# A change to a kernel

A Trainium2 kernel in raw Bass. Each change is traced through the code before it is run; then its result is given, and at the end why.

## The inputs

From the reference program:

~~~python
D_MODEL = 1024
BATCH = 1
SEQ = 1024
DEPTH = 1
DEC_BATCH = 8
DEC_SEQ = 1
PAST_LEN = 2048
PAGE_SIZE = 128
MLA_HEADS = 8
MLA_Q_RANK = 256
MLA_KV_RANK = 128
MLA_NOPE_DIM = 64
MLA_ROPE_DIM = 32
MLA_V_DIM = 64
MLA_LATENT = MLA_KV_RANK + MLA_ROPE_DIM
DIL_PATTERNS = ((128, 1), (512, 4), (2048, 16))
DIL_GROUP_HEADS = 4
DIL_HEADS = DIL_GROUP_HEADS * len(DIL_PATTERNS)
DIL_HEAD_DIM = 64
D_FF = 2816
ROPE_THETA = 10000.0
RMS_EPS = 1e-6
Q_BLOCK = 128
N_BRANCHES = 2
IN_SPLITS = (MLA_Q_RANK, MLA_KV_RANK, MLA_ROPE_DIM,
             DIL_HEADS * DIL_HEAD_DIM, DIL_HEADS * DIL_HEAD_DIM, DIL_HEADS * DIL_HEAD_DIM,
             N_BRANCHES * D_MODEL)
IN_COLS = sum(IN_SPLITS)
kernel_name = "mla_dilated_gated_macaron_step"
~~~

The reference program's inputs, by name, type and shape:

~~~text
x_prompt: float32 [1, 1024, 1024]
x_sample: float32 [8, 1, 1024]
cache_mla: float32 [1, 160, 128, 160]
cache_win0: float32 [1, 8, 128, 2, 4, 64]
cache_win1: float32 [1, 8, 512, 2, 4, 64]
cache_win2: float32 [1, 8, 2048, 2, 4, 64]
page_table: int32 [8, 16]
norm_ffn1: float32 [1, 1024]
ffn1_w_gate: float32 [1, 1024, 2816]
ffn1_w_up: float32 [1, 1024, 2816]
ffn1_w_down: float32 [1, 2816, 1024]
norm_mix: float32 [1, 1024]
w_in: float32 [1, 1024, 4768]
b_gate: float32 [1, 2048]
mla_q_norm: float32 [1, 256]
mla_kv_norm: float32 [1, 128]
mla_w_uq: float32 [1, 256, 768]
mla_w_uk: float32 [1, 128, 8, 64]
mla_w_uv: float32 [1, 128, 8, 64]
w_o_mla: float32 [1, 512, 1024]
w_o_dil: float32 [1, 256, 1024]
w_out: float32 [1, 1024, 1024]
norm_ffn2: float32 [1, 1024]
ffn2_w_gate: float32 [1, 1024, 2816]
ffn2_w_up: float32 [1, 1024, 2816]
ffn2_w_down: float32 [1, 2816, 1024]
norm_final: float32 [1024]
~~~

## The kernel

This version passes the check below. Parts that the changes do not touch are left out, as marked.

~~~python
from contextlib import ExitStack
import numpy as np
import concourse.bass as bass
from concourse import mybir
F32 = mybir.dt.float32
F32R = mybir.dt.float32r
BF16 = mybir.dt.bfloat16
U16 = mybir.dt.uint16
I32 = mybir.dt.int32
ALU = mybir.AluOpType
ACT = mybir.ActivationFunctionType
AX = mybir.AxisListType.X
P = 128
D = 1024
KD = D // P
SEQ = 1024
NS = 8
TOK = SEQ + NS
PAST = 2048
TILES = [(0, 352), (352, 352), (704, 328)]
NT = len(TILES)
# ... lines 22 to 28 left out
GH = 4
HD = 64
STRIDE = [1, 4, 8]
SLOT_HEAD = [0, 2, 1, 3]
MH = 8
NPG = PAST // P
LAT = 160
MSCALE = float(96 ** -0.5)
DSCALE = float(HD ** -0.5)
# ... lines 38 to 41 left out
U_GATE = U_V + 6
U_MIX = U_GATE + 16
# ... lines 44 to 47 left out
RAW = 2
UW = 1024
PW = 768
G_NORM = [0, 8, 16, 24]
G_Q, G_KV, G_BIAS = 32, 34, 35
N_GAIN = 51
# ... lines 54 to 59 left out
NREC = 8
class Tally:
    def __init__(self, sem):
        self.sem, self.k = sem, 0
# ... lines 64 to 67 left out
def build(nc, io):
    with ExitStack() as ctx:
        def sem(name):
            return ctx.enter_context(nc.semaphore(name))
        def sb(name, shape, dt=F32):
            return ctx.enter_context(nc.sbuf_tensor(name, shape, dt))
        rope_m = sb("rope_m", [P, TOK])
        gains = sb("gains", [P, N_GAIN])
        ident = sb("ident", [P, P])
        ones = sb("ones", [P, P])
        identb = sb("identb", [P, P], BF16)
        masks = sb("masks", [P, 3 * P], BF16)
# ... lines 80 to 82 left out
        pages = sb("pages", [1, NS * NPG], I32)
        bias_col = sb("bias_col", [P, 2])
        st_negm = sb("st_negm", [P, 8])
        st_max = sb("st_max", [P, 8])
        st_den = sb("st_den", [P, 8])
        st_rden = sb("st_rden", [P, 8])
        qs_all = sb("qs_all", [P, MH, NS])
        samp = sb("samp", [P, 4 * NG, NS])
        ckv_s = sb("ckv_s", [P, NS])
        kr_s = sb("kr_s", [32, NS])
# ... lines 93 to 97 left out
        def at(offset, name, shape, dt=F32):
            n = 4
            for s in shape[1:]:
                n *= s
            assert offset % 32 == 0 and offset + n <= ARENA, (name, offset, n)
            return nc.alloc_sbuf_tensor_at(name, shape, dt, offset=base + offset)
# ... lines 104 to 117 left out
        cq = at(66048, "cq", [P, 2, TOK])
        ckv = at(74304, "ckv", [P, TOK])
        kr = at(78432, "kr", [P, TOK])
# ... lines 121 to 125 left out
        rot = at(108160, "rot", [P, 2, TW])
        samp_nat = at(105344, "samp_nat", [NS, 4 * NG, P])
# ... lines 128 to 146 stand in the diff
        lt_hi = at(24576, "lt_hi", [P, 4, 512], F32R)
        lt_lo = at(32768, "lt_lo", [P, 4, 512], F32R)
        krm = at(40960, "krm", [96, 4, 512], F32R)
        kr_nat = at(49152, "kr_nat", [P, 2, NPG, 96])
# ... lines 151 to 164 left out
        dprobsT = at(32768, "dprobsT", [P, NPG, NS * MH])
# ... lines 166 to 194 left out
        ps = ctx.enter_context(nc.psum_tensor("ps", [P, 8, 512], F32))
# ... lines 196 to 203 left out
        split_done = sem("split_done")
# ... lines 205 to 221 left out
        proj_ready = sem("proj_ready")
        act_read = sem("act_read")
# ... lines 224 to 227 left out
        stored = [sem(f"stored{s}") for s in range(3)]
        v_ready = sem("v_ready")
        v_evac = sem("v_evac")
        v_stored = [sem(f"v_stored{s}") for s in range(2)]
# ... lines 232 to 238 left out
        snat_stored = sem("snat_stored")
        lat_stored = sem("lat_stored")
        pw_landed = sem("pw_landed")
        pw_hi_done = sem("pw_hi_done")
        pw_split = sem("pw_split")
# ... lines 244 to 257 stand in the diff
        probs_done = sem("probs_done")
        pT_ready = sem("pT_ready")
        pT_even = sem("pT_even")
# ... lines 261 to 268 stand in the diff
        x_kept = sem("x_kept")
        x_back = sem("x_back")
        latn_landed = [sem(f"latn_landed{s}") for s in range(NS // 2)]
# ... lines 272 to 317 left out
        def tile(t):
            return slice(TILES[t][0], TILES[t][0] + TILES[t][1])
# ... lines 320 to 343 left out
        def group_tile(g, n):
            s, per = STRIDE[g], SEQ // P // STRIDE[g]
            first = n // per + (n % per) * P * s
# ... lines 347 to 354 left out
            return 3 * (c - 4) + t + 1
# ... lines 356 to 368 stand in the diff
            return z.rearrange("p (b x) -> p b x", x=136)[:, :, 0:MH].rearrange("p b h -> p h b")
        DD_N, DD_T, DD_X, DD_P, DD_LAST = 8, 9, 10, 11, 12
        DD_PARTS = {DD_LAST: range(0, 3), DD_LAST + 2: range(3, 6), DD_LAST + 4: range(6, NS)}
        DD_S = [ps[0:32, 6, 256:384], ps[0:32, 6, 384:512], ps[0:32, 7, 256:384]]
        win_in = [io["cache_win0"], io["cache_win1"], io["cache_win2"]]
# ... lines 374 to 376 left out
        def _(sp):
# ... lines 378 to 402 left out
            for part in ((0, N2A), (N2A, N2)):
# ... lines 404 to 408 left out
                if part[0] == 0:
                    sp.wait_ge(down_evac, 2 + 24 * NPAIR)
                    sp.dma_start(io["x_mid"], x[:].rearrange("p m t -> p (m t)")).then_inc(x_kept, 16)
# ... lines 412 to 434 stand in the diff
                sp.dma_start(q_g[g % 2][:], io["q_T"][g].rearrange("c p t -> p c t")).then_inc(g_landed[g % 2], 16)
                sp.dma_start(k_g[g % 2][:], io["k_T"][g].rearrange("c p t -> p c t")).then_inc(g_landed[g % 2], 16)
                s = STRIDE[g]
                sp.dma_start(v_g[g % 2][:].rearrange("p (r b) c -> p r b c", r=s),
                             io["v_nat"][:, g * 256:(g + 1) * 256].rearrange("(b p r) c -> p r b c", p=P, r=s)
# ... lines 440 to 445 left out
            sp.wait_ge(snat_stored, 16 * 10)
            sp.wait_ge(latn_read, NS)
            for b in range(NS):
                sp.dma_start(q_b[:, b], io["q_nat"][b:b + 1].to_broadcast([P, NG * 256])).then_inc(kvd_landed[b], 16)
                for g, (w, d) in enumerate(GROUPS):
# ... lines 451 to 457 stand in the diff
            def load_records(g):
                for k in range(NREC):
                    sp.wait_ge(rec_stored[k], 16 * (3 if g == 2 else 2))
                sp.dma_start(recs[:, g], io["rec"][g].rearrange("(n p) c -> p n c", p=P)).then_inc(recs_landed, 16)
            for s, (g, n) in enumerate(GSTEPS):
# ... lines 463 to 491 left out
                                 io["gates"].rearrange("(a m) p t -> m p a t", a=2)[m][:, :, tile(t)]
# ... lines 493 to 524 left out
        def _(pool):
# ... lines 526 to 563 left out
            pool.wait_ge(x_kept, 16)
# ... lines 565 to 567 left out
            split_unit(n, n % RING, 16 * (n // RAW + 1), U_V, (w_hi[:, V_SLOT[3]], w_lo[:, V_SLOT[3]]))
# ... lines 569 to 590 stand in the diff
                pool.wait_ge(kvd_landed[b], 64)
                if b >= 2:
                    pool.wait_ge(dd_v, b - 1)
                nc.gpsimd.tensor_tensor(qk_d[:, b % 2], kv_d[:, :, b, 0:256],
                                        q_b[:, b].rearrange("p (g c) -> p g c", g=NG), ALU.mult).then_inc(dd_pool, 1)
# ... lines 596 to 601 left out
        def _(pe):
            mm = nc.tensor.matmul
            def mm3(out, wh, wl, xh, xl, start, stop):
                a = mm(out, wh, xh, start=start, stop=False)
                mm(out, wh, xl, start=False, stop=False)
                return a, mm(out, wl, xh, start=False, stop=stop)
# ... lines 608 to 760 left out
            A0 = n_act_read(15, 2)
            for i in range(4):
                for k in range(4):
# ... lines 764 to 853 stand in the diff
                if k == 0 and b % 2 == 0:
                    pe.wait_ge(latn_landed[b // 2], 16 * 2 * NPG)
                if k == 0:
                    pe.wait_ge(kr_packed, b + 1)
                if u >= 2:
# ... lines 859 to 868 stand in the diff
            pe.wait_ge(qs_kept, 10)
            for h in range(MH):
                last = mm(ps[:, 0, h * NS:(h + 1) * NS], wukT[:, h * P:(h + 1) * P], qs_all[0:64, h],
# ... lines 872 to 894 left out
            dm.by(nc.tensor.transpose(ps[0:NS, 7, 64:64 + P], ckv_s[:], ident[:]))
            pe.wait_ge(dm_v, 15)
            pe.wait_ge(dm_act, 8)
            for b in range(NS):
                out = ps[0:MH, b // 4, (b % 4) * P:(b % 4 + 1) * P]
# ... lines 900 to 906 stand in the diff
                last = nc.tensor.transpose(ps[:, 2, b * MH:(b + 1) * MH], olatT[:, b * P:(b + 1) * P],
                                           ident[0:MH, 0:MH])
# ... lines 909 to 977 left out
            def gvalues(s):
# ... lines 979 to 986 left out
                for j in range(GH):
                    h = SLOT_HEAD[j]
                    for k in range(2 if two else 1):
                        kt = n - 1 + k if two else n
                        last = mm(ps[:, 6 + s % 2, j * HD:(j + 1) * HD],
# ... lines 992 to 998 stand in the diff
                    gscores(s + 1)
# ... lines 1000 to 1074 left out
        def _(act):
# ... lines 1076 to 1225 left out
            act.dma_start(io["q_nat"].rearrange("b (g c) -> b g c", g=NG), nat[:, :, 0:256]).then_inc(snat_stored, 16)
            for g in range(NG):
                act.dma_start(win_out[g][:, GROUPS[g][0] - 1, 0].rearrange("b h e -> b (h e)"), nat[:, g, 256:512]
                              ).then_inc(snat_stored, 16)
# ... lines 1230 to 1242 stand in the diff
                        w = TILES[t][1]
                        act.wait_ge(proj_ready, 12 * i + (P0 + 3 * k + t + 1))
# ... lines 1245 to 1297 stand in the diff
            for k in range(3):
                da.by(A(by_sequence(z_rope[32 * k:32 * k + 32]), qs_all[64:96], ACT.Copy))
            da.by(A(q_rope[:].rearrange("p b h -> p h b"), qs_all[64:96], ACT.Copy))
# ... lines 1301 to 1307 left out
            da.by(A(dprobs[:], ps[0:64, 0:4, :].rearrange("p a c -> p (a c)"), ACT.Exp,
                    bias=s_stat[:, 3:4], scale=MSCALE, accum_out=s_stat[:, 4:5]))
# ... lines 1310 to 1317 left out
            def dsampled(s):
                if s == DD_X:
                    act.wait_ge(dd_v, N_DDX)
                    for g in range(NG):
                        dda.by(A(p_d[:, g], DD_S[g], ACT.Exp, bias=n_d[:, 5:6], scale=DSCALE,
                                 accum_out=n_d[:, 6 + g:7 + g]))
                    dda.by(A(n_d[:, 10:13], n_d[:, 0:3], ACT.Exp, bias=n_d[:, 5:6], scale=DSCALE,
                             accum_out=n_d[:, 9:10]))
            def gcopy_odd(s):
                two = prev_tile(*GSTEPS[s])
                act.wait_ge(gT_ready, 2 * s + 2)
# ... lines 1329 to 1335 stand in the diff
                w = 256 if two else P
                act.wait_ge(gneg_done, s + 1)
                for j in range(GH):
                    last = A(gprobs[:, s % 2, 256 * j:256 * j + w],
                             ps[:, 2 * (s % 2) + j // 2, 256 * (j % 2):256 * (j % 2) + w], ACT.Exp,
                             bias=rec[:, s % NREC, 256 + j:257 + j], scale=DSCALE,
                             accum_out=rec[:, s % NREC, 260 + j:261 + j])
# ... lines 1343 to 1361 left out
        def _(dve):
            V = nc.vector
            def reciprocal(q, t):
                dve.wait_ge(std_done, 3 * q + t + 1)
                V.reciprocal(rstd[:, tile(t)], rstd[:, tile(t)]).then_inc(r_done, 1)
# ... lines 1367 to 1506 left out
            for k in range(3):
# ... lines 1508 to 1569 stand in the diff
                                ALU.add).then_inc(q_zeroed, 1)
            V.tensor_copy(samp[64:96, 0:MH], qs_all[96:128]).then_inc(qs_kept, 1)
            dve.wait_ge(qs_kept, 9)
            V.tensor_tensor(qs_all[64:96], qs_all[64:96], samp[64:96, 0:MH], ALU.add).then_inc(qs_kept, 1)
# ... lines 1574 to 1713 left out
            for g in range(NG):
                last = V.tensor_tensor(wgt[:, g], dsum[:, 1], nm[g], ALU.subtract)
# ... lines 1716 to 1820 left out
    kr = np.concatenate([w_in[:, c_kr:c_q], w_in[:, c_kr + 16:c_q], w_in[:, c_kr:c_kr + 16],
                         np.zeros((D, 64), w_in.dtype)], axis=1)
    units.append(down_cols(kr, slice(0, P)))
    for g in range(NG):
        for c0 in (c_q, c_k):
# ... lines 1826 to 1834 left out
        cols = slice(m * P, m * P + P)
# ... lines 1836 to 1855 left out
        half = dim // 2
# ... lines 1857 to 1863 left out
    rope_m = np.concatenate([c, c, -s, s] * 2)
    i, j = np.arange(P)[:, None], np.arange(P)[None, :]
    seen = np.concatenate([j >= i, j <= i, (j <= i) & ((i - j) % 2 == 0)], axis=1)
    masks = np.where(seen, 0.0, -1e30)
# ... lines 1868 to 1903 left out
    io = {}
    for name, a in arrays.items():
        io[name] = nc.dram_tensor(f"in_{name}", a.shape, mybir.dt.from_np(a.dtype), kind="ExternalInput").ap()
    for name, shape in SCRATCH.items():
        io[name] = nc.dram_tensor(f"scratch_{name}", shape, F32, kind="Internal").ap()
    for name, shape in OUTPUTS.items():
        io[name] = nc.dram_tensor(f"out_{name}", shape, F32, kind="ExternalOutput").ap()
# ... lines 1911 to 1916 left out
    for g, (win, _) in enumerate(GROUPS):
# ... lines 1918 to 1926 left out
~~~

## The check

Each version is built for the chip and then run in the instruction-level simulator with its race detector on. The run must end, and the outputs must be finite and agree with the reference within bounds. A version can fail by a data race, a semaphore race, a deadlock, NaN or inf, wrong values, a read of memory that it has not written, or a refusal by the build. The simulator fills memory that was never written with NaN and refuses most reads of bytes that still belong to an earlier tile. The race detector takes semaphore waits and drains, with what follows from them, as order. Queue order serves between TensorE's matmuls and transposes, except in the row-tile case below; on another engine it does not order a compute instruction's write after an earlier compute instruction's read, whatever the distance. It also counts as data races, when nothing orders them, two engines on one PSUM bank and 32-partition quadrant, reads included; two matmuls from different row tiles of one tiling mode into one bank and quadrant; and two Pool instructions in which different Q7 cores both read or both write the same 16 partitions, the cores being counted from each operand's start partition. A wait on an engine's compute instruction covers its earlier compute instructions. Most reads of SBUF or PSUM bytes last written under another tensor's name are refused, padding included.

## Change 1, to the kernel above

~~~diff
--- before.py
+++ after.py
@@ -128,19 +128,19 @@
         rq = at(111488, "rq", [P, TOK])
         rope_c = at(115616, "rope_c", [P, TOK])
         rope_s = at(119744, "rope_s", [P, TOK])
-        cq_hi = at(0, "cq_hi", [P, 2, TOK], F32R)
-        cq_lo = at(8256, "cq_lo", [P, 2, TOK], F32R)
-        ckv_hi = at(16512, "ckv_hi", [P, TOK], F32R)
-        ckv_lo = at(20640, "ckv_lo", [P, TOK], F32R)
-        kT = [at(24768, "kT0", [P, TOK]), at(28896, "kT1", [P, TOK])]
-        pw_raw = at(33024, "pw_raw", [P, PW])
-        pw_hi = at(36096, "pw_hi", [P, PW], F32R)
-        pw_lo = at(39168, "pw_lo", [P, PW], F32R)
-        v_pair = at(42240, "v_pair", [P, 8, P])
-        probs = at(46336, "probs", [P, 2, 1024])
-        probsT = at(54528, "probsT", [P, 2, 1024])
-        qT = [at(66048, "qT0", [P, TOK]), at(70176, "qT1", [P, TOK])]
-        o_pair = at(74304, "o_pair", [P, 8, P])
+        cq_hi = at(131808, "cq_hi", [P, 2, TOK], F32R)
+        cq_lo = at(140064, "cq_lo", [P, 2, TOK], F32R)
+        ckv_hi = at(148320, "ckv_hi", [P, TOK], F32R)
+        ckv_lo = at(152448, "ckv_lo", [P, TOK], F32R)
+        pw_raw = at(115616, "pw_raw", [P, PW])
+        pw_hi = at(118688, "pw_hi", [P, PW], F32R)
+        pw_lo = at(121760, "pw_lo", [P, PW], F32R)
+        kT = [[at(66048 + 4096 * h, f"kT0{h}", [P, SEQ]) for h in range(2)],
+              [at(4096 * h, f"kT1{h}", [P, SEQ]) for h in range(2)]]
+        qT = [[at(8192 + 8256 * p + 4128 * h, f"qT{p}{h}", [P, TOK]) for h in range(2)] for p in range(2)]
+        v_pair = [at(24704, "v_pair0", [P, 8, P]), at(57472, "v_pair1", [P, 8, P])]
+        probsT = [at(28800, "probsT0", [P, 2, 6, 256]), at(41088, "probsT1", [P, 2, 8, 256])]
+        probs = [at(61568, "probs0", [P, 1024]), at(74304, "probs1", [P, 1024])]
         om_hi = at(82560, "om_hi", [P, 4, TOK], F32R)
         om_lo = at(99072, "om_lo", [P, 4, TOK], F32R)
         latn = at(115616, "latn", [P, NS * NPG, LAT])
@@ -244,14 +244,10 @@
         c_hi_done = sem("c_hi_done")
         c_ready = sem("c_ready")
         kT_rope = sem("kT_rope")
-        q_ready = sem("q_ready")
-        q_copied = sem("q_copied")
-        q_roped = sem("q_roped")
+        pj_ready = sem("pj_ready")
+        pj_act = sem("pj_act")
+        pj_dve = sem("pj_dve")
         qs_kept = sem("qs_kept")
-        k_ready = sem("k_ready")
-        k_copied = sem("k_copied")
-        vp_ready = sem("vp_ready")
-        vp_copied = sem("vp_copied")
         scores_ready = sem("scores_ready")
         max_done = sem("max_done")
         negmax_done = sem("negmax_done")
@@ -261,8 +257,7 @@
         pT_odd = sem("pT_odd")
         pv_ready = sem("pv_ready")
         rden_done = sem("rden_done")
-        o_kept = sem("o_kept")
-        oT_ready = sem("oT_ready")
+        p_scaled = sem("p_scaled")
         om_hi_done = sem("om_hi_done")
         om_done = sem("om_done")
         dec_landed = sem("dec_landed")
@@ -356,13 +351,39 @@
         N_VST = [4 + 2 * NG, 4]
         def n_rope_add(e):
             return 4 * (e // 3) + e % 3 + 1 + (e % 3 == 2)
-        STEPS = [(h, i) for h in range(2) for i in range(8)]
+        STEPS = [(h, n) for n in range(8) for h in range(2)]
         PT_GROUPS = []
-        for s, (h, i) in enumerate(STEPS):
-            for a in range(0, i + 1, 4):
-                PT_GROUPS.append((s, a, min(4, i + 1 - a)))
-        GROUP_OF = [[n for n, gr in enumerate(PT_GROUPS) if gr[0] == s] for s in range(16)]
+        for s, (h, n) in enumerate(STEPS):
+            for a in range(0, n + 1, 4):
+                PT_GROUPS.append((s, a, min(4, n + 1 - a)))
+        GROUP_OF = [[g for g, gr in enumerate(PT_GROUPS) if gr[0] == s] for s in range(16)]
         assert len(PT_GROUPS) == 24
+        N_MLA = 64
+        OM_MLA, OM_ALL = 16, 18
+        def pj_act_count(j):
+            return 9 * (j // 10) + min(j % 10 + 1, 9)
+        def pj_dve_count(j):
+            return 9 * (j // 10) + (8 if j % 10 == 8 else min(j % 10 + 1, 9))
+        def pT_done(k):
+            last = GROUP_OF[4 * (k % 4) + 3][-1] + 1
+            return 12 * (k // 4) + (last + 1) // 2, 12 * (k // 4) + last // 2
+        def filler(S):
+            i, s = divmod(S, 16)
+            j = None
+            first = 4 if i == 0 else 0
+            if i < 3 and first <= s < first + 10:
+                j = 10 * (i + 1) + s - first
+            pv = {5: (4 * i, (0, 1)), 9: (4 * i + 1, (0, 1)), 10: (4 * i + 1, (2, 3)), 13: (4 * i + 2, (0, 1)),
+                  14: (4 * i + 2, (2, 3)), 15: (4 * i + 2, (4, 5))}
+            if i > 0:
+                pv.update({1: (4 * i - 1, (0, 1, 2)), 2: (4 * i - 1, (3, 4, 5)), 3: (4 * i - 1, (6, 7))})
+            k, kbs = pv.get(s, (None, ()))
+            return j, k, kbs
+        def pv_ends(S):
+            _, k, kbs = filler(S)
+            return k if k is not None and kbs[-1] == 2 * (k % 4) + 1 else None
+        def latent_slot(b):
+            return (b + NS // 2) % NS
         GSTEPS = [(g, n) for g in range(NG) for n in range(8)]
         V_SLOT = [U_V % RING, (U_V + 1) % RING, (U_V + 2) % RING, (U_V + 3) % RING]
         def by_sequence(z):
@@ -412,23 +433,26 @@
             for n in range(4 * N2 + RAW, U_MIX):
                 sp.wait_ge(split_done, n - RAW + 1)
                 load_unit(n, n % RAW)
-            sp.wait_ge(proj_ready, 96)
-            sp.dma_start(pw_raw[:], io["pairw"][0]).then_inc(pw_landed, 16)
             sp.wait_ge(const_landed, 16 * N_CONST)
             sp.wait_ge(x_kept, 16)
             sp.wait_ge(rope_add, 4 * 12)
-            sp.wait_ge(split_done, U_MIX)
+            sp.wait_ge(v_ready, 9)
+            sp.dma_start(pw_raw[:], io["pairw"][0]).then_inc(pw_landed, 16)
+            sp.wait_ge(proj_ready, 96)
             for p in range(4):
-                with sp.Fori(0, 2 * NPG) as j:
-                    page = sp.value_load(pages[0:1, bass.ds(j + 2 * NPG * p, 1)], min_val=0,
-                                         max_val=io["cache_mla"].shape[1] - 1)
-                    sp.dma_start(latn[:, bass.ds(j + 2 * NPG * p, 1), :],
-                                 io["cache_mla"][0, bass.ds(page, 1)].rearrange("a p c -> p a c")
-                                 ).then_inc(latn_landed[p], 16)
                 if p < 3:
                     sp.wait_ge(pw_split, p + 1)
                     sp.dma_start(pw_raw[:], io["pairw"][p + 1]).then_inc(pw_landed, 16)
-            sp.wait_ge(om_done, 9)
+                if p == 2:
+                    sp.wait_ge(pj_ready, 40)
+                with sp.Fori(0, NPG) as j:
+                    for k in range(2):
+                        page = sp.value_load(pages[0:1, bass.ds(2 * j + (2 * NPG * p + k), 1)], min_val=0,
+                                             max_val=io["cache_mla"].shape[1] - 1)
+                        sp.dma_start(latn[:, bass.ds(2 * j + (NPG * latent_slot(2 * p) + k), 1), :],
+                                     io["cache_mla"][0, bass.ds(page, 1)].rearrange("a p c -> p a c")
+                                     ).then_inc(latn_landed[p], 16)
+            sp.wait_ge(om_done, OM_MLA)
             sp.dma_start(wukT[:], io["wukT"]).then_inc(dec_landed, 16)
             sp.dma_start(wuv[:], io["wuv"]).then_inc(dec_landed, 16)
             def load_group(g):
@@ -451,7 +475,7 @@
                     sp.dma_start(kv_d[:, g, b], win_in[g][b].rearrange("(i d) k h e -> d i (k h e)", d=d)[0]
                                  ).then_inc(kvd_landed[b], 16)
                 if b == 1:
-                    sp.wait_ge(om_done, 11)
+                    sp.wait_ge(om_done, OM_ALL)
                     for k, name in enumerate(("q_rows", "k_rows", "v_rows")):
                         sp.dma_start(u_d[:, k], io[name]).then_inc(qd_landed, 16)
                     load_group(1)
@@ -569,22 +593,23 @@
             split_units(U_GATE, U_MIX)
             assert U_GATE % RING == 0 and (U_V - 2) % RING == 0
             assert (U_PROJ + 2) % RING == 0 and U_MIX % RING == 0 and U_FFN2 % RING == 0
-            with pool.Fori(0, 4) as i:
+            for i in range(4):
                 pool.wait_ge(pw_landed, 16 * i + 16)
-                pool.wait_ge(vp_ready, 2 * i + 1)
+                if i > 0:
+                    pool.wait_ge(pj_ready, 10 * i)
                 nc.gpsimd.tensor_tensor(pw_hi[:], pw_raw[:], zero[:].to_broadcast([P, PW]),
                                         ALU.add).then_inc(pw_hi_done, 1)
                 pool.wait_ge(pw_hi_done, i + 1)
                 nc.gpsimd.tensor_tensor(pw_lo[:], pw_raw[:], pw_hi[:].bitcast(F32),
                                         ALU.subtract).then_inc(pw_split, 1)
-            pool.wait_ge(o_kept, 65)
+            pool.wait_ge(pv_ready, 16)
             for b in range(NS):
                 if b % 2 == 0:
                     pool.wait_ge(latn_landed[b // 2], 16 * 2 * NPG)
                 if b >= 2:
                     pool.wait_ge(lt_ready, 4 * (b - 1))
                 nc.gpsimd.tensor_tensor(kr_nat[:, b % 2].rearrange("p n (c f) -> p n c f", c=3),
-                                        latn[:, b * NPG:(b + 1) * NPG, P:LAT].unsqueeze(2).to_broadcast([P, NPG, 3, 32]),
+                                        latn[:, latent_slot(b) * NPG:(latent_slot(b) + 1) * NPG, P:LAT].unsqueeze(2).to_broadcast([P, NPG, 3, 32]),
                                         zero[:].unsqueeze(2).unsqueeze(3).to_broadcast([P, NPG, 3, 32]), ALU.add
                                         ).then_inc(kr_packed, 1)
             for b in range(NS):
@@ -764,90 +789,96 @@
                     def free(t, k=k, i=i):
                         pe.wait_ge(act_read, 12 * i + (A0 + 3 * (k - 2) + t + 1))
                     chunk(4 * i + (U_GATE + k), k, 3 * (k % 2), free, 1)
-            pe.sem_inc(vp_ready, 1)
-            pe.wait_ge(c_ready, 2)
-            for i in range(4):
-                pe.wait_ge(pw_split, i + 1)
-                for h in range(2):
-                    for t in range(NT):
-                        b = 3 * h + t
-                        if b == 0:
-                            pe.wait_ge(probs_done, 16 * i + 1)
-                        if b == 4:
-                            pe.wait_ge(om_done, 2 * i + 1)
-                        for k in range(2):
-                            cols = slice((2 * h + k) * P, (2 * h + k + 1) * P)
-                            _, last = mm3(ps[:, b, 0:TILES[t][1]], pw_hi[:, cols], pw_lo[:, cols],
-                                          cq_hi[:, k, tile(t)], cq_lo[:, k, tile(t)], k == 0, k == 1)
-                        last.then_inc(q_ready, 1)
-                pe.wait_ge(o_kept, 16 * i + 1)
-                pe.wait_ge(c_ready, 3)
-                for c in range(2):
-                    half = slice(512 * c, 512 * c + 512)
-                    _, last = mm3(ps[:, 6 + c, :], pw_hi[:, 512:640], pw_lo[:, 512:640],
+            pe.wait_ge(c_ready, 3)
+            def projection(j, bank):
+                i, e = divmod(j, 10)
+                if e == 0:
+                    pe.wait_ge(pw_split, i + 1)
+                if e < 2:
+                    half = slice(512 * e, 512 * e + 512)
+                    _, last = mm3(ps[:, bank, :], pw_hi[:, 512:640], pw_lo[:, 512:640],
                                   ckv_hi[:, half], ckv_lo[:, half], True, True)
-                    last.then_inc(k_ready, 1)
-                pe.wait_ge(k_copied, 4 * i + 4)
-                for n in range(8):
-                    out = ps[:, 6 + n // 4, (n % 4) * P:(n % 4 + 1) * P]
-                    cols = slice(n * P, n * P + P)
-                    mm(out, ckv_hi[:, cols], pw_hi[:, 640:768], start=True, stop=False)
-                    mm(out, ckv_lo[:, cols], pw_hi[:, 640:768], start=False, stop=False)
-                    last = mm(out, ckv_hi[:, cols], pw_lo[:, 640:768], start=False, stop=True)
-                    if n % 4 == 3:
-                        last.then_inc(vp_ready, 1)
-                pe.wait_ge(q_copied, 6 * i + 6)
-                pe.wait_ge(q_roped, 6 * i + 6)
-                pe.wait_ge(vp_copied, 2 * i + 2)
-                pe.wait_ge(kT_rope, 6)
-                def scores(s):
-                    h, n = STEPS[s]
-                    if s > 0:
-                        pe.wait_ge(probs_done, 16 * i + s)
-                    for a in range(0, n + 1, 4):
-                        w = min(4, n + 1 - a) * P
-                        bank = 2 * (s % 2) + a // 4
-                        diag = n < a + 4
-                        last = mm(ps[:, bank, 0:w], qT[h][:, n * P:(n + 1) * P], kT[h][:, a * P:a * P + w],
-                                  start=True, stop=not diag)
-                        if diag:
-                            last = mm(ps[:, bank, w - P:w], identb[:], masks[:, P:2 * P], start=False, stop=True)
-                    last.then_inc(scores_ready, 1)
-                def transposes(s):
-                    pe.wait_ge(probs_done, 16 * i + s + 2)
-                    for gr in GROUP_OF[s]:
-                        _, a, w = PT_GROUPS[gr]
-                        pe.wait_ge(pT_odd if gr % 2 else pT_even, 12 * i + gr // 2 + 1)
-                        for k in range(w):
-                            last = nc.tensor.transpose(ps[:, 4 + gr % 2, k * P:(k + 1) * P],
-                                                       probs[:, s % 2, (a + k) * P:(a + k + 1) * P], ident[:])
-                        last.then_inc(pT_ready, 1)
-                def values(s):
-                    h, n = STEPS[s]
-                    for gr in GROUP_OF[s]:
-                        pe.wait_ge(pT_odd if gr % 2 else pT_even, 12 * i + gr // 2 + 2)
-                    if s >= 2:
-                        pe.wait_ge(o_kept, 16 * i + s)
-                    for k in range(n + 1):
-                        last = mm(ps[:, 6 + s % 2, 0:HD], probsT[:, s % 2, k * P:(k + 1) * P],
-                                  v_pair[:, k, h * HD:(h + 1) * HD], start=k == 0, stop=k == n)
+                elif e < 8:
+                    h, t = divmod(e - 2, NT)
+                    for k in range(2):
+                        cols = slice((2 * h + k) * P, (2 * h + k + 1) * P)
+                        _, last = mm3(ps[:, bank, 0:TILES[t][1]], pw_hi[:, cols], pw_lo[:, cols],
+                                      cq_hi[:, k, tile(t)], cq_lo[:, k, tile(t)], k == 0, k == 1)
+                else:
+                    for n in range(4):
+                        out = ps[:, bank, n * P:(n + 1) * P]
+                        cols = slice((4 * (e - 8) + n) * P, (4 * (e - 8) + n + 1) * P)
+                        mm(out, ckv_hi[:, cols], pw_hi[:, 640:768], start=True, stop=False)
+                        mm(out, ckv_lo[:, cols], pw_hi[:, 640:768], start=False, stop=False)
+                        last = mm(out, ckv_hi[:, cols], pw_lo[:, 640:768], start=False, stop=True)
+                last.then_inc(pj_ready, 1)
+            def scores(S):
+                i, s = divmod(S, 16)
+                h, n = STEPS[s]
+                if S >= 2:
+                    pe.wait_ge(probs_done, S - 1)
+                if s == 0:
+                    pe.wait_ge(pj_act, pj_act_count(10 * i + 7))
+                    pe.wait_ge(pj_dve, pj_dve_count(10 * i + 7))
+                    pe.wait_ge(kT_rope, 4 if i == 0 else 10)
+                for a in range(0, n + 1, 4):
+                    w = min(4, n + 1 - a) * P
+                    bank = 2 * (S % 2) + a // 4
+                    diag = n < a + 4
+                    last = mm(ps[:, bank, 0:w], qT[i % 2][h][:, n * P:(n + 1) * P], kT[i % 2][h][:, a * P:a * P + w],
+                              start=True, stop=not diag)
+                    if diag:
+                        last = mm(ps[:, bank, w - P:w], identb[:], masks[:, P:2 * P], start=False, stop=True)
+                last.then_inc(scores_ready, 1)
+            def transposes(S):
+                i, s = divmod(S, 16)
+                pe.wait_ge(p_scaled, S + 1)
+                for gr in GROUP_OF[s]:
+                    _, a, w = PT_GROUPS[gr]
+                    if 24 * i + gr >= 2:
+                        pe.wait_ge(pT_odd if gr % 2 else pT_even, 12 * i + gr // 2)
+                    for k in range(w):
+                        last = nc.tensor.transpose(ps[:, 4 + gr % 2, k * P:(k + 1) * P],
+                                                   probs[S % 2][:, (a + k) * P:(a + k + 1) * P], ident[:])
+                    last.then_inc(pT_ready, 1)
+            def values(k, kbs):
+                i, g = divmod(k, 4)
+                if kbs[0] == 0:
+                    even, odd = pT_done(k)
+                    pe.wait_ge(pT_even, even)
+                    pe.wait_ge(pT_odd, odd)
+                    pe.wait_ge(pj_act, pj_act_count(10 * i + 9))
+                    pe.wait_ge(pj_dve, pj_dve_count(10 * i + 9))
+                    if k >= 2:
+                        pe.wait_ge(om_done, k - 1)
+                for kb in kbs:
+                    c0 = P if kb == 2 * g + 1 else 0
+                    for h in range(2):
+                        last = mm(ps[h * HD:(h + 1) * HD, 6, (k % 2) * 256 + c0:(k % 2) * 256 + 256],
+                                  v_pair[i % 2][:, kb, h * HD:(h + 1) * HD], probsT[k % 2][:, h, kb, c0:256],
+                                  start=kb == 0, stop=kb == 2 * g + 1, skip_group_check=True)
+                if kbs[-1] == 2 * g + 1:
                     last.then_inc(pv_ready, 1)
-                scores(0)
-                for s in range(16):
-                    if s < 15:
-                        scores(s + 1)
-                    if s > 0:
-                        values(s - 1)
-                    transposes(s)
-                values(15)
-                pe.wait_ge(o_kept, 16 * i + 17)
-                pe.wait_ge(pT_even, 12 * i + 13)
-                pe.wait_ge(pT_odd, 12 * i + 13)
-                for n in range(8):
-                    last = nc.tensor.transpose(ps[:, 4 + n // 4, (n % 4) * P:(n % 4 + 1) * P], o_pair[:, n],
-                                               ident[:])
-                    if n % 4 == 3:
-                        last.then_inc(oT_ready, 1)
+            for j in range(10):
+                if 2 <= j < 8:
+                    pe.wait_ge(act_read, A0 + 42 + (j - 2) + 1)
+                if j == 8:
+                    pe.wait_ge(pj_act, pj_act_count(1))
+                    pe.wait_ge(pj_dve, pj_dve_count(1))
+                projection(j, 6 + j if j < 2 else j - 2)
+            scores(0)
+            for S in range(N_MLA):
+                if S < N_MLA - 1:
+                    scores(S + 1)
+                j, k, kbs = filler(S)
+                if j is not None:
+                    pe.wait_ge(pj_act, pj_act_count(j - 1))
+                    pe.wait_ge(pj_dve, pj_dve_count(j - 1))
+                    projection(j, 7)
+                if k is not None:
+                    values(k, kbs)
+                transposes(S)
+            values(15, range(8))
             dm = Tally(dm_pe)
             def latents_T(u):
                 b, k = divmod(u, 4)
@@ -859,10 +890,10 @@
                     pe.wait_ge(lt_lo_done, 2 * (u - 1))
                 for j in range(4):
                     page = 4 * k + j
-                    nc.tensor.transpose(ps[:, 4 + u % 2, j * P:(j + 1) * P], latn[:, b * NPG + page, 0:P], ident[:])
+                    nc.tensor.transpose(ps[:, 4 + u % 2, j * P:(j + 1) * P], latn[:, latent_slot(b) * NPG + page, 0:P], ident[:])
                     last = nc.tensor.transpose(ps[0:96, 6 + u % 2, j * P:(j + 1) * P], kr_nat[:, b % 2, page], ident[:])
                 last.then_inc(lt_ready, 1)
-            pe.wait_ge(om_done, 9)
+            pe.wait_ge(om_done, OM_MLA)
             latents_T(0)
             latents_T(1)
             pe.wait_ge(dec_landed, 32)
@@ -900,7 +931,7 @@
                 heads = slice(b * MH, (b + 1) * MH)
                 mm(out, s_newT[:, heads], ckv_nat[:], start=True, stop=False)
                 for j in range(NPG):
-                    last = mm(out, dprobsT[:, j, heads], latn[:, b * NPG + j, 0:P], start=False, stop=j == NPG - 1)
+                    last = mm(out, dprobsT[:, j, heads], latn[:, latent_slot(b) * NPG + j, 0:P], start=False, stop=j == NPG - 1)
                 last.then_inc(latn_read, 1)
             pe.wait_ge(dm_v, 16)
             for b in range(NS):
@@ -992,7 +1023,7 @@
                                   gprobsT[:, s % 2, 256 * j + k * P:256 * j + k * P + P],
                                   v_g[g % 2][:, kt, h * HD:(h + 1) * HD], start=k == 0, stop=k == (1 if two else 0))
                 last.then_inc(go_ready, 1)
-            pe.wait_ge(om_done, 11)
+            pe.wait_ge(om_done, OM_ALL)
             gscores(0)
             for s in range(24):
                 if s < 23:
@@ -1230,13 +1261,25 @@
                 for name, c in (("q_rows", 0), ("k_rows", 256)):
                     act.dma_start(io[name].rearrange("(b h) (g e) -> b g h e", h=GH, g=NG)[:, g],
                                   nat[:, g, c:c + 256].rearrange("b (h e) -> b h e", h=GH)).then_inc(snat_stored, 16)
+            act.wait_ge(x_kept, 16)
+            for k in range(2):
+                A(cq_hi[:, k], cq[:, k], ACT.Copy).then_inc(c_hi_done, 1)
+            A(ckv_hi[:], ckv[:], ACT.Copy).then_inc(c_hi_done, 1)
+            act.wait_ge(c_ready, 2)
+            def rope_rows(par, h, r):
+                A(kT[par][h][r:r + 32], kr[64:96, 0:SEQ], ACT.Copy).then_inc(kT_rope, 1)
+            for h in range(2):
+                for r in (64, 96):
+                    rope_rows(0, h, r)
+            A(ckv_s[:], ckv[:, SEQ:TOK], ACT.Copy).then_inc(kT_rope, 1)
+            A(kr_s[:], kr[64:96, SEQ:TOK], ACT.Copy).then_inc(kT_rope, 1)
             P0 = 3 * N_CHUNK
             A0 = n_act_read(15, 2)
-            with act.Fori(0, 4) as i:
+            for i in range(4):
                 for k in range(4):
                     slot = 1 + k % 2
                     act.wait_ge(stored[slot], 32 * i + (64 + 16 * (k // 2)))
-                    A(bias_col[:, k % 2:k % 2 + 1], gains[:, bass.ds(4 * i + (G_BIAS + k), 1)], ACT.Copy
+                    A(bias_col[:, k % 2:k % 2 + 1], gains[:, G_BIAS + 4 * i + k:G_BIAS + 4 * i + k + 1], ACT.Copy
                       ).then_inc(bias_ready, 1)
                     act.wait_ge(bias_ready, 4 * i + (k + 1))
                     for t in range(NT):
@@ -1245,53 +1288,74 @@
                         A(stage[:, slot, tile(t)], ps[:, 3 * (k % 2) + t, 0:w], ACT.Sigmoid,
                           bias=bias_col[:, k % 2:k % 2 + 1]).then_inc(act_read, 1)
                     act.wait_ge(act_read, 12 * i + (A0 + 3 * k + 3))
-                    act.dma_start(io["gates"][bass.ds(4 * i + k, 1)].rearrange("a p t -> p (a t)"),
+                    act.dma_start(io["gates"][4 * i + k],
                                   stage[:, slot]).then_inc(stored[slot], 16)
-            act.wait_ge(proj_ready, 96)
-            for k in range(2):
-                A(cq_hi[:, k], cq[:, k], ACT.Copy).then_inc(c_hi_done, 1)
-            A(ckv_hi[:], ckv[:], ACT.Copy).then_inc(c_hi_done, 1)
-            for h in range(2):
-                for r in (64, 96):
-                    A(kT[h][r:r + 32, 0:SEQ], kr[64:96, 0:SEQ], ACT.Copy).then_inc(kT_rope, 1)
-            A(ckv_s[:], ckv[:, SEQ:TOK], ACT.Copy).then_inc(kT_rope, 1)
-            A(kr_s[:], kr[64:96, SEQ:TOK], ACT.Copy).then_inc(kT_rope, 1)
-            for s in (probs_done, pT_odd):
-                act.sem_inc(s, 1)
-            act.wait_ge(stored[1], 64 + 16 * 8)
-            act.wait_ge(stored[2], 64 + 16 * 8)
+            def projected(j):
+                i, e = divmod(j, 10)
+                if e == 9:
+                    return
+                bank = (7 if i > 0 else 6 + e if e < 2 else 6 if e == 8 else e - 2)
+                act.wait_ge(pj_ready, j + 1)
+                if e < 2:
+                    A(kT[i % 2][0][0:64, 512 * e:512 * e + 512], ps[0:64, bank, :], ACT.Copy).then_inc(pj_act, 1)
+                elif e < 8:
+                    h, t = divmod(e - 2, NT)
+                    A(qT[i % 2][h][0:64, tile(t)], ps[0:64, bank, 0:TILES[t][1]], ACT.Copy).then_inc(pj_act, 1)
+                else:
+                    A(v_pair[i % 2][:, 0:4], ps[:, bank, :].rearrange("p (n e) -> p n e", n=4), ACT.Copy
+                      ).then_inc(pj_act, 1)
+            def exponential(S):
+                h, n = STEPS[S % 16]
+                w = (n + 1) * P
+                act.wait_ge(negmax_done, S + 1)
+                if S >= 2:
+                    act.wait_ge(pT_ready, 24 * ((S - 2) // 16) + GROUP_OF[(S - 2) % 16][-1] + 1)
+                A(probs[S % 2][:, 0:w], ps[:, 2 * (S % 2):2 * (S % 2) + 2, :].rearrange("p a c -> p (a c)")[:, 0:w],
+                  ACT.Exp, bias=st_negm[:, S % 8:S % 8 + 1], scale=MSCALE,
+                  accum_out=st_den[:, S % 8:S % 8 + 1]).then_inc(probs_done, 1)
+            def copy_odd(S):
+                i, s = divmod(S, 16)
+                h, n = STEPS[s]
+                k = 4 * i + n // 2
+                for gr in GROUP_OF[s]:
+                    if gr % 2:
+                        _, a, w = PT_GROUPS[gr]
+                        act.wait_ge(pT_ready, 24 * i + gr + 1)
+                        if k >= 2:
+                            act.wait_ge(pv_ready, k - 1)
+                        A(probsT[k % 2][:, h, a:a + w, (n % 2) * P:(n % 2) * P + P],
+                          ps[:, 5, 0:w * P].rearrange("p (k c) -> p k c", k=w), ACT.Copy).then_inc(pT_odd, 1)
+            def keep_om(k):
+                i, g = divmod(k, 4)
+                if k == 0:
+                    act.wait_ge(stored[1], 64 + 16 * 8)
+                    act.wait_ge(stored[2], 64 + 16 * 8)
+                    act.wait_ge(snat_stored, 160)
+                    for s in range(2):
+                        act.wait_ge(v_stored[s], 16 * N_VST[s])
+                act.wait_ge(pv_ready, k + 1)
+                A(om_hi[:, i, g * 256:(g + 1) * 256], ps[:, 6, (k % 2) * 256:(k % 2) * 256 + 256], ACT.Copy
+                  ).then_inc(om_hi_done, 1)
+            for j in range(9):
+                projected(j)
             act.wait_ge(lat_stored, 32)
-            act.wait_ge(snat_stored, 160)
-            for s in range(2):
-                act.wait_ge(v_stored[s], 16 * N_VST[s])
-            with act.Fori(0, 4) as i:
-                for h in range(2):
-                    for t in range(NT):
-                        act.wait_ge(q_ready, 6 * i + (3 * h + t + 1))
-                        A(qT[h][0:64, tile(t)], ps[0:64, 3 * h + t, 0:TILES[t][1]], ACT.Copy).then_inc(q_copied, 1)
-                for c in range(2):
-                    act.wait_ge(k_ready, 2 * i + (c + 1))
-                    A(kT[0][0:64, 512 * c:512 * c + 512], ps[0:64, 6 + c, :], ACT.Copy).then_inc(k_copied, 1)
-                act.wait_ge(vp_ready, 2 * i + 2)
-                A(v_pair[:, 0:4], ps[:, 6, :].rearrange("p (n e) -> p n e", n=4), ACT.Copy).then_inc(vp_copied, 1)
-                def copy_odd(s):
-                    for gr in GROUP_OF[s]:
-                        if gr % 2:
-                            _, a, w = PT_GROUPS[gr]
-                            act.wait_ge(pT_ready, 24 * i + (gr + 1))
-                            A(probsT[:, s % 2, a * P:(a + w) * P], ps[:, 5, 0:w * P], ACT.Copy).then_inc(pT_odd, 1)
-                for s in range(16):
-                    h, n = STEPS[s]
-                    act.wait_ge(negmax_done, 16 * i + (s + 1))
-                    w = (n + 1) * P
-                    A(probs[:, s % 2, 0:w], ps[:, 2 * (s % 2):2 * (s % 2) + 2, :].rearrange("p a c -> p (a c)")[:, 0:w],
-                      ACT.Exp, bias=st_negm[:, s % 8:s % 8 + 1], scale=MSCALE,
-                      accum_out=st_den[:, s % 8:s % 8 + 1]).then_inc(probs_done, 1)
-                    if s > 0:
-                        copy_odd(s - 1)
-                copy_odd(15)
+            exponential(0)
+            for S in range(N_MLA):
+                if S > 0:
+                    copy_odd(S - 1)
+                if S < N_MLA - 1:
+                    exponential(S + 1)
+                j, _, _ = filler(S)
+                if j is not None:
+                    projected(j)
+                if pv_ends(S) is not None:
+                    keep_om(pv_ends(S))
+                if S < 4:
+                    rope_rows(1, S // 2, 64 + 32 * (S % 2))
+            copy_odd(N_MLA - 1)
+            keep_om(15)
             da = Tally(dm_act)
-            act.wait_ge(om_done, 9)
+            act.wait_ge(om_done, OM_MLA)
             A(z_rope[:], zero[0:96].to_broadcast([96, NS * 136]), ACT.Copy).then_inc(q_zeroed, 1)
             act.wait_ge(qs_kept, 10)
             act.wait_ge(q_zeroed, 3)
@@ -1329,7 +1393,7 @@
                 w = 256 if two else P
                 A(gprobsT[:, s % 2, 512:1024].rearrange("p (j c) -> p j c", j=2)[:, :, 0:w],
                   ps[:, 5, :].rearrange("p (j c) -> p j c", j=2)[:, :, 0:w], ACT.Copy).then_inc(gT_odd, 1)
-            act.wait_ge(om_done, 11)
+            act.wait_ge(om_done, OM_ALL)
             for s in range(24):
                 dsampled(s)
                 two = prev_tile(*GSTEPS[s])
@@ -1508,62 +1572,78 @@
                 dve.wait_ge(c_hi_done, k + 1)
                 src, hi, lo = ((cq[:, k], cq_hi[:, k], cq_lo[:, k]) if k < 2 else (ckv[:], ckv_hi[:], ckv_lo[:]))
                 V.tensor_tensor(lo, src, hi.bitcast(F32), ALU.subtract).then_inc(c_ready, 1)
-            for s in (pT_even, o_kept, om_done):
-                dve.sem_inc(s, 1)
-            with dve.Fori(0, 4) as i:
-                for h in range(2):
-                    for t in range(NT):
-                        dve.wait_ge(q_ready, 6 * i + (3 * h + t + 1))
-                        V.tensor_tensor(qT[h][64:128, tile(t)], ps[64:128, 3 * h + t, 0:TILES[t][1]],
-                                        rope_m[64:128, tile(t)], ALU.mult).then_inc(q_roped, 1)
-                    dve.wait_ge(q_copied, 6 * i + (3 * h + 3))
-                    dve.wait_ge(q_roped, 6 * i + (3 * h + 3))
-                    V.tensor_copy(qs_all[:, bass.ds(2 * i + h, 1), :],
-                                  qT[h][:, SEQ:TOK].rearrange("p (a b) -> p a b", a=1)).then_inc(qs_kept, 1)
-                for c in range(2):
-                    dve.wait_ge(k_ready, 2 * i + (c + 1))
-                    V.tensor_copy(kT[1][0:64, 512 * c:512 * c + 512], ps[64:128, 6 + c, :]).then_inc(k_copied, 1)
-                dve.wait_ge(vp_ready, 2 * i + 3)
-                V.tensor_copy(v_pair[:, 4:8], ps[:, 7, :]).then_inc(vp_copied, 1)
-                def row_max(s):
-                    h, n = STEPS[s]
-                    w = (n + 1) * P
-                    dve.wait_ge(scores_ready, 16 * i + (s + 1))
-                    V.tensor_reduce(st_max[:, s % 8:s % 8 + 1],
-                                    ps[:, 2 * (s % 2):2 * (s % 2) + 2, :].rearrange("p a c -> p (a c)")[:, 0:w],
-                                    axis=AX, op=ALU.max).then_inc(max_done, 1)
-                    dve.wait_ge(max_done, 16 * i + (s + 1))
-                    V.tensor_scalar(st_negm[:, s % 8:s % 8 + 1], st_max[:, s % 8:s % 8 + 1], -MSCALE, None, ALU.mult
-                                    ).then_inc(negmax_done, 1)
-                def keep_o(s):
-                    h, n = STEPS[s]
-                    dve.wait_ge(pv_ready, 16 * i + (s + 1))
-                    V.reciprocal(st_rden[:, s % 8:s % 8 + 1], st_den[:, s % 8:s % 8 + 1]).then_inc(rden_done, 1)
-                    dve.wait_ge(rden_done, 16 * i + (s + 1))
-                    V.tensor_scalar(o_pair[:, n, h * HD:(h + 1) * HD], ps[:, 6 + s % 2, 0:HD],
-                                    st_rden[:, s % 8:s % 8 + 1], None, ALU.mult).then_inc(o_kept, 1)
-                def copy_even(s):
-                    for gr in GROUP_OF[s]:
-                        if gr % 2 == 0:
-                            _, a, w = PT_GROUPS[gr]
-                            dve.wait_ge(pT_ready, 24 * i + (gr + 1))
-                            V.tensor_copy(probsT[:, s % 2, a * P:(a + w) * P], ps[:, 4, 0:w * P]).then_inc(pT_even, 1)
-                row_max(0)
-                for s in range(16):
-                    if s < 15:
-                        row_max(s + 1)
-                    if s > 0:
-                        keep_o(s - 1)
-                    copy_even(s)
-                keep_o(15)
-                for c in range(2):
-                    half = slice(512 * c, 512 * c + 512)
-                    dve.wait_ge(oT_ready, 2 * i + (c + 1))
-                    V.tensor_scalar(om_hi[:, bass.ds(i, 1), half], ps[:, 4 + c:5 + c, :], 1.0, None, ALU.mult
-                                    ).then_inc(om_hi_done, 1)
-                    dve.wait_ge(om_hi_done, 2 * i + (c + 1))
-                    V.tensor_tensor(om_lo[:, bass.ds(i, 1), half], ps[:, 4 + c:5 + c, :],
-                                    om_hi[:, bass.ds(i, 1), half].bitcast(F32), ALU.subtract).then_inc(om_done, 1)
+            def projected(j):
+                i, e = divmod(j, 10)
+                if e == 8:
+                    return
+                bank = (7 if i > 0 else 6 + e if e < 2 else 7 if e == 9 else e - 2)
+                dve.wait_ge(pj_ready, j + 1)
+                if e < 2:
+                    V.tensor_copy(kT[i % 2][1][0:64, 512 * e:512 * e + 512], ps[64:128, bank, :]).then_inc(pj_dve, 1)
+                elif e < 8:
+                    h, t = divmod(e - 2, NT)
+                    V.tensor_tensor(qT[i % 2][h][64:128, tile(t)], ps[64:128, bank, 0:TILES[t][1]],
+                                    rope_m[64:128, tile(t)], ALU.mult).then_inc(pj_dve, 1)
+                    if t == NT - 1:
+                        dve.wait_ge(pj_act, pj_act_count(j))
+                        dve.wait_ge(pj_dve, pj_dve_count(j))
+                        V.tensor_copy(qs_all[:, 2 * i + h], qT[i % 2][h][:, SEQ:TOK]).then_inc(qs_kept, 1)
+                else:
+                    V.tensor_copy(v_pair[i % 2][:, 4:8], ps[:, bank, :].rearrange("p (n e) -> p n e", n=4)
+                                  ).then_inc(pj_dve, 1)
+            def row_max(S):
+                h, n = STEPS[S % 16]
+                w = (n + 1) * P
+                dve.wait_ge(scores_ready, S + 1)
+                V.tensor_reduce(st_max[:, S % 8:S % 8 + 1],
+                                ps[:, 2 * (S % 2):2 * (S % 2) + 2, :].rearrange("p a c -> p (a c)")[:, 0:w],
+                                axis=AX, op=ALU.max).then_inc(max_done, 1)
+                dve.wait_ge(max_done, S + 1)
+                V.tensor_scalar(st_negm[:, S % 8:S % 8 + 1], st_max[:, S % 8:S % 8 + 1], -MSCALE, None, ALU.mult
+                                ).then_inc(negmax_done, 1)
+            def scale(S):
+                h, n = STEPS[S % 16]
+                w = (n + 1) * P
+                dve.wait_ge(probs_done, S + 1)
+                V.reciprocal(st_rden[:, S % 8:S % 8 + 1], st_den[:, S % 8:S % 8 + 1]).then_inc(rden_done, 1)
+                dve.wait_ge(rden_done, S + 1)
+                V.tensor_scalar(probs[S % 2][:, 0:w], probs[S % 2][:, 0:w], st_rden[:, S % 8:S % 8 + 1], None, ALU.mult
+                                ).then_inc(p_scaled, 1)
+            def copy_even(S):
+                i, s = divmod(S, 16)
+                h, n = STEPS[s]
+                k = 4 * i + n // 2
+                for gr in GROUP_OF[s]:
+                    if gr % 2 == 0:
+                        _, a, w = PT_GROUPS[gr]
+                        dve.wait_ge(pT_ready, 24 * i + gr + 1)
+                        if k >= 2:
+                            dve.wait_ge(pv_ready, k - 1)
+                        V.tensor_copy(probsT[k % 2][:, h, a:a + w, (n % 2) * P:(n % 2) * P + P],
+                                      ps[:, 4, 0:w * P].rearrange("p (k c) -> p k c", k=w)).then_inc(pT_even, 1)
+            def om_lower(k):
+                i, g = divmod(k, 4)
+                cols = slice(g * 256, (g + 1) * 256)
+                dve.wait_ge(om_hi_done, k + 1)
+                V.tensor_tensor(om_lo[:, i, cols], ps[:, 6, (k % 2) * 256:(k % 2) * 256 + 256],
+                                om_hi[:, i, cols].bitcast(F32), ALU.subtract).then_inc(om_done, 1)
+            for j in range(10):
+                projected(j)
+                if j == 7:
+                    row_max(0)
+            for S in range(N_MLA):
+                if S > 0:
+                    copy_even(S - 1)
+                scale(S)
+                if S < N_MLA - 1:
+                    row_max(S + 1)
+                j, _, _ = filler(S)
+                if j is not None:
+                    projected(j)
+                if pv_ends(S) is not None:
+                    om_lower(pv_ends(S))
+            copy_even(N_MLA - 1)
+            om_lower(15)
             dv = Tally(dm_v)
             for z in (z_hi, z_lo):
                 V.tensor_tensor(z[:], zero[:].to_broadcast([P, NS * 136]), zero[:].to_broadcast([P, NS * 136]),
~~~

### Trace

1. Hunks in order.
- Arena: cq_hi..ckv_lo go to 131808..156576 and pw_* to 115616..124832. kT, qT, v_pair, probsT and probs are doubled.
- Semaphores: pj_ready, pj_act, pj_dve and p_scaled replace nine names.
- Helpers: STEPS becomes n-major; filler and latent_slot are new.
- SP: pw_raw loads earlier, latent pages are permuted, and om_done 9/11 becomes 16/18.
- Pool: waits pj_ready and pv_ready.
- PE: projections use bank 7, PV writes bank 6 transposed.
- ACT: cq_hi, ckv_hi and rope rows come before the gates; keep_om is new.
- DVE: scale works in place on probs; om_lower is new.

2. Space. kT1 is 0..8192 and the four qT run 8192..24704. v_pair0 ends at 28800, probsT0 (12288 bytes) at 41088, probsT1 (16384) at 57472, v_pair1 at 61568, probs0 at 65664. kT0 is 66048..74240 over cq (to 74304). probs1 is 74304..78400 over ckv[0:1024]; kr at 78432 and ckv[1024:1032] at 78400 stay whole. No live pair overlaps.

3. Does kT0 overwrite cq too early? The rope rows follow `act.wait_ge(c_ready, 2)`. DVE's first two subtractions, which read cq, are then done, and they waited on c_hi_done 1 and 2, so ACT's own reads of cq are ordered as well. That wait also covers earlier DVE work on kr. Rows 0:64 come after pj_ready, which follows `pe.wait_ge(c_ready, 3)`.

4. cq_hi at 131808 is written after `x_kept` 16. The arena lines for x and the weight ring are left out, so the old occupant cannot be confirmed. For pw_raw over rope_c, SP waits rope_add 48, x_kept and v_ready 9. The low buffers lie where earlier activations probably lived; their first writers come after the gates (proj_ready 96 in ACT, pj_ready in DVE).

5. Latents against cq_hi and pw. latent_slot(0)=4, so p=0 begins at 115616+64*640=156576, exactly the end of ckv_lo. p=1 covers 177056..197536. p=2 goes to slot 0 at 115616, after `pj_ready, 40`. Projection 30 needed pw_split 4, so Pool's last read of pw_raw and PE's reads of pw and cq are over. Pages 2j+k over 16 trips cover 32 pages, and latn_landed reaches 512. All three printed readers use latent_slot(b), and Pool's packing and PE's latents_T wait for landed[b//2]. The dropped split_done U_MIX is implied by proj_ready 96 if each chunk waits for its split, which is unseen; pw_split 1 also follows Pool's gate splits in its queue.

6. Counts. ACT skips e=9 and DVE skips e=8. pj_act_count(8)=pj_act_count(9)=9; pj_dve_count(8)=8 and (9)=9. These match.

7. First projections: j=2..7 use banks 0..5 with act_read A0+43..A0+48, which is exactly gate i=3, k=2 and 3. j=8 and 9 use banks 6 and 7 after counts of 2. scores(0) waits for 8 and 8 and is issued after projection 9. DVE runs row_max(0) before projected(9), but PE does not need that one yet. This start does not lock. Banks 6 and 7 before j=0 had hidden users; c_ready 3 covers DVE's, and ACT's ahead of c_hi_done 3.

8. Steady trip S=16: PE issues scores(17) (probs_done 16), projection 20 (counts of 19: 18 and 18), then transposes(16) (p_scaled 17). DVE runs copy_even(15), scale(16), row_max(17), projected(20). ACT runs copy_odd(15), exponential(17) (negmax_done 18, pT_ready through step 15). Each wait looks back to issued work. scores(16) at S=15 needs j≤17, finished at S=11, and kT_rope 10, reached after S=3.

9. Bank 4 or 5 reuse: group G=24i+gr waits for G//2 copies of its parity. G=2 waits for one even copy. Correct.

10. probsT. The pair for g covers steps 4g..4g+3. values(0) at S=5 needs copies through step 3, made in trip 4. Overwriting with k waits pv_ready k-1, meaning values(k-2) ended: k=2 (from step 8) needs values(0), ended at 5; k=4 from S=16 needs values(2), ended at 15. Even k needs 6 blocks, odd k 8, as allocated. For kb=2g+1 only columns 128:256 are read, the part that n=2g+1 wrote. No NaN read appears.

11. PSUM flags in bank 6. Halves alternate by k, and start at kb=0 clears the whole bank over its quadrants, as the Trainium skill's PSUM page says. Group k-1 is already complete, since filler runs the groups serially, and h=0 and h=1 use different quadrants. Projections use bank 7, so nothing clears an open group.

12. Bank conflict in bank 6: values(k) waits only om_done k-1, which is om_lower(k-2). Could keep_om or om_lower(k-1) still read the other half? Take k=1: om_lower(0) sits in DVE trip 5, before scale(6). transposes(6) waits p_scaled 7 and precedes values(1) at S=9. The tightest in-loop case ends k=2 at S=15 and starts k=3 at S=17; transposes(16) waits p_scaled 17, behind om_lower(2).

13. The end lacks that gap: k=14 ends at S=63, and transposes(63) waits p_scaled 64, which precedes om_lower(14). But values(15) waits pT_even 48, and the 48th increment is copy_even(63), queued behind om_lower(14). pT_odd 48 likewise follows keep_om(14). Closed by pT_done(15)=(48,48).

14. Softmax columns and probs. exponential(S) waits for the last transpose group of S-2, which itself followed p_scaled. st_den is rewritten at S+8 behind negmax_done S+9. st_rden's old read goes through p_scaled, PE and pT_ready back to DVE. Scaling before PV gives the same result as scaling after it.

15. Double buffers: j=20 overwrites kT[0] after pj_ready 21, behind scores(15) in PE order. j=28 at S=24 overwrites v_pair[0], last read by values(3) at S=19. Bank 7 reads by ACT (0:64) and DVE (64:128) are in different quadrants; a full-height read by one engine comes before the next projection's wait.

16. om_hi and om_lo. The waits on stored, snat_stored and v_stored moved into keep_om(0), ahead of the first om write; om_lower follows om_hi_done. lat_stored still precedes exponential(1) over ckv. The removed o_pair and oT_ready have no printed reader.

17. Tail: om_done ends at 16, and two later increments make 18 as 9+2 made 11. Pool's kr_nat (49152..61440) overlaps probsT1 and v_pair1 and waits pv_ready 16, after the last PE read. Decode banks 4 and 5 follow om_done 16, behind both last copies. Whether a hidden line waits on om_hi_done with an old literal, or on part of latn_read, cannot be seen.

18. Operands: F32 stationary of 64 columns into partitions 64:128 of a bank is an allowed column tile. DVE's two inputs for qT both start at 64. Engine writes to PSUM are absent.

19. Weighing: no printed line gives a certain fault. The riskiest new access is PV writing bank 6 beside om_lower's read, closed by p_scaled in the loop and by pT_even and pT_odd 48 at the end. What remains is hidden layout and hidden counts. The forecast is a pass.

Verdict before the run: it passes the check (chance of passing: 77 in 100).

### Result

The version passed the check. It also gave the right result on a Trainium2 chip.

## Why change 1 passed

A near version failed with a data race:

~~~text
RaceCondition: Single-core race (core 0)
WRITE(latn_99) without proper synchronization with prior op READ(ckv_lo_79) which is PE instruction #7520, but this WRITE is only synchronized with PE instructions through #7515. The current op is SDMA packets on HWDGE queue of SP (qSPDynamicHW) engines 0,1,2,3,4,5,6,7,8,9,10,11,12,13,14,15 (#144 on engine 0).
Prior Instruction I-9624 :  PE Matmult out=[dt.float32@ps_set+3584:[[4096, 128], [1, 512]]] in=[dt.float32r@ckv_lo_79_set+512:[[1032, 128], [1, 512]], dt.float32r@pw_hi_81_set+512:[[768, 128], [1, 128]]] start_tensor_calc=False stop_tensor_calc=False tile_size=(128, 128) tile_position=(0, 0) 
[cut]
~~~

From that version to this one:

~~~diff
--- before.py
+++ after.py
@@ -129,8 +129,8 @@
         rope_c = at(115616, "rope_c", [P, TOK])
         rope_s = at(119744, "rope_s", [P, TOK])
-        cq_hi = at(132064, "cq_hi", [P, 2, TOK], F32R)
-        cq_lo = at(140320, "cq_lo", [P, 2, TOK], F32R)
-        ckv_hi = at(148576, "ckv_hi", [P, TOK], F32R)
-        ckv_lo = at(152704, "ckv_lo", [P, TOK], F32R)
+        cq_hi = at(131808, "cq_hi", [P, 2, TOK], F32R)
+        cq_lo = at(140064, "cq_lo", [P, 2, TOK], F32R)
+        ckv_hi = at(148320, "ckv_hi", [P, TOK], F32R)
+        ckv_lo = at(152448, "ckv_lo", [P, TOK], F32R)
         pw_raw = at(115616, "pw_raw", [P, PW])
         pw_hi = at(118688, "pw_hi", [P, PW], F32R)
~~~

The tightest place is the join between `ckv_lo` and the first latent pages. `latent_slot(0)` is 4, so the first page starts at 115616 + 64·640 = 156576. `ckv_lo` at 152448 takes 4128 bytes and ends at 156576. The placement `at(152448, "ckv_lo", ...)` keeps them disjoint, and it must: for p = 0 SP waits only for `pw_split` 1 and earlier work, while the key and value projections of all four pairs still have to read `ckv_lo`. Only p = 2 waits for `pj_ready` 40, before pages go over `pw_raw` and `cq_hi`.

In the near version all four split tensors sat 256 bytes higher, so `ckv_lo` ended at 156832 and its columns 968 to 1031 shared bytes with page 64. The message's PE read starts at `ckv_lo` column 512 and takes 512 columns, so it includes 968 to 1023. It uses `pw_hi+512` and PSUM element 3584, bank 7: a key projection with e = 1, likely j = 1. The `latn` write was ordered only through PE instruction #7515, the read is #7520. The latent load is the same in both versions; only the addresses differ.

The deciding rule comes from the code's offsets, the stated check and the message: a DMA write over bytes that PE reads needs an order or disjoint bytes. The Trainium skill's DMA page says that DMA engines do not wait on semaphores themselves: the issuing sequencer must wait before it dispatches the DMA.

The trace in hindsight. The forecast was right. Step 5 decided it: it put the first latent page at 156576, "exactly the end of ckv_lo", and recounts correctly as 152448 + 4128. It did not spell out that p = 0 has no wait on `pj_ready`, so the exact fit is the only guard; step 19 put the greatest risk in PSUM bank 6 instead. That access is closed as steps 12 and 13 say. One detail of step 1 is false: `probs` is not doubled. It was one tensor of two 1024-column halves (8192 bytes) and is now two tensors of 4096 bytes each; and `probsT` grows from 8192 to 28672 bytes, more than double. Step 2 uses the right sizes, so nothing later rests on it. The pass settles, for the check, the doubts resting on left-out lines: the old occupants under `cq_hi` in step 4, the dropped `split_done` wait in step 5, and the unseen literals for `om_hi_done` and `latn_read` in step 17.

To carry over. When working buffers are packed against a region that a DMA fills early, compute the last byte of each buffer and the first byte of the page actually loaded first, slot permutation included. Where they overlap at all, look for a wait on the buffer's last reader before that load.
